# A change to a kernel

A Trainium2 kernel in raw Bass. Each change is traced through the code before it is run; then its result is given, and at the end why.

## The inputs

From the reference program:

~~~python
D_MODEL = 1024
BATCH = 1
SEQ = 256
DEPTH = 2
GRID_W = 64
CTX_LEN = 256
D_MIX = 1024
HEAD_DIM = 64
EPS = 1e-6
A_GROUPS = 4
A_WIDTH = A_GROUPS * HEAD_DIM
CHUNK = 128
B_HEADS = 8
B_KV_HEADS = 2
B_GROUP = B_HEADS // B_KV_HEADS
B_WIDTH = B_HEADS * HEAD_DIM
B_KV_WIDTH = B_KV_HEADS * HEAD_DIM
Q_BLOCK = 128
ATTN_SCALE = HEAD_DIM ** -0.5
ROPE_THETA = 10000.0
HALF_ROT = HEAD_DIM // 2
ROPE_FREQS = HALF_ROT // 2
C_HEADS = 4
C_WIDTH = C_HEADS * HEAD_DIM
M_CHUNK = 128
F_BIAS_LO = 3.0
F_BIAS_HI = 6.0
SPLIT_SIZES = (A_WIDTH, A_WIDTH, A_WIDTH,
               B_WIDTH, B_KV_WIDTH, B_KV_WIDTH, B_WIDTH,
               C_WIDTH, C_WIDTH, C_WIDTH, C_WIDTH, C_WIDTH, 4 * C_HEADS)
D_IN = 3 * A_WIDTH + 2 * B_WIDTH + 2 * B_KV_WIDTH + 5 * C_WIDTH + 4 * C_HEADS
N_MIXERS = 2
N_A_LAYERS = (DEPTH + 1) // 2
N_B_LAYERS = DEPTH // 2
ATTN_SCALE_2 = HEAD_DIM ** -0.5
A_DILATED = ((128, 1), (512, 4), (2048, 16))
A_N_GROUPS = 3
B_HEADS_2 = D_MODEL // HEAD_DIM
def setup_inputs(seed=0):
    out = dict(first_inputs(seed))
    for name, value in second_inputs(seed + 1).items():
        if name != "x":
            out[name + "_2"] = value
    return out
def setup_inputs(seed=0):
    import zlib
    import numpy as np
    out = dict(_drawn_inputs(seed))
    spreads = {}
    factors = {'b_ada': 4.506,
     'g_norm': 5.502,
     'b_s': 8.0,
     'g_q': 8.0,
     'g_k': 8.0,
     'g_head': 8.0,
     'norm_mix_2': 8.0,
     'norm_ffn_2': 4.813,
     'rel_bias_2': 4.696,
     'a_q_norm_2': 8.0,
     'a_k_norm_2': 8.0,
     'b_f_bias_2': 8.0,
     'b_q_norm_2': 8.0,
     'b_k_norm_2': 8.0,
     'router_group_b_2': 7.751,
     'router_expert_b_2': 8.0}
    for name, (base, spread) in spreads.items():
        noise = np.random.default_rng([zlib.crc32(name.encode()), seed]).standard_normal(out[name].shape)
        drawn = base * np.exp(spread * noise) if base else spread * noise
        out[name] = __import__('jax').numpy.asarray(drawn.astype(out[name].dtype))
    for name, factor in factors.items():
        out[name] = (out[name] * factor).astype(out[name].dtype)
    return out
~~~

## The kernel

This version passes the check below. Parts that the changes do not touch are left out, as marked.

~~~python
from contextlib import ExitStack
import numpy as np
import concourse.bass as bass
from concourse import mybir
F32 = mybir.dt.float32
F32R = mybir.dt.float32r
ALU = mybir.AluOpType
ACT = mybir.ActivationFunctionType
AX = mybir.AxisListType
D = 1024
KB = D // 128
T = 4
# ... lines 13 to 27 left out
PLACES = ((0,), (0, 1), (1,), (1,))
# ... lines 29 to 46 stand in the diff
UNITS_BLOCK1 = 20
def max_steps(group):
    t0, blocks, _ = group
# ... lines 50 to 53 left out
        for half in range(2):
# ... lines 55 to 57 left out
    for n, (lo, hi) in enumerate(CHUNKS):
# ... lines 59 to 65 left out
    for n, (lo, hi) in enumerate(CHUNKS):
# ... lines 67 to 73 left out
    for half in range(2):
# ... lines 75 to 91 left out
def build(nc, A, out):
    es = ExitStack()
    with es:
        def sb(name, cols, rows=128):
            return es.enter_context(nc.sbuf_tensor(name, [rows, cols], F32))[:, :]
# ... lines 97 to 101 left out
        XT = sb("XT", KB * 512).rearrange("p (k n) -> p k n", k=KB)
# ... lines 103 to 116 left out
        XP = split("XP", 2 * KB * 256, q_at).rearrange("p (s k n) -> p s k n", s=2, k=KB)
        HP = split("HP", 2 * 1024, acc_at).rearrange("p (s n) -> p s n", s=2)
        gr_at = nc.sbuf_base
        GRf = sb("GR", 2 * D)
        GR = GRf.rearrange("p (s d) -> p s d", s=2)
# ... lines 122 to 124 left out
        K = sb("K", NK)
        VA, VB, VD = sb("VA", NVA), sb("VB", 48), sb("VD", 96)
        vrows = Qf[:, 4000:4384]
        silu_c = sb("silu_c", 40)
        M1 = sb("M1", 96).rearrange("p (l s j) -> p l s j", l=2, s=2)
        M2 = sb("M2", 96).rearrange("p (l j) -> p l j", l=2)
        A1 = sb("A1", 32).rearrange("p (l s j) -> p l s j", l=2, s=2)
        A2 = sb("A2", 32).rearrange("p (l s j) -> p l s j", l=2, s=2)
        GQK = sb("GQK", 2 * 128).rearrange("p (l d) -> p l d", l=2)
        GH = sb("GH", 512).rearrange("p (l d) -> p l d", l=2)
        BG = sb("BG", 32).rearrange("p (l d) -> p l d", l=2)
# ... lines 136 to 142 stand in the diff
        E = Ef.rearrange("p (a n) -> p a n", a=2)
        small = sb("small", 1000)
# ... lines 145 to 158 left out
        ps = es.enter_context(nc.psum_tensor("ps", [128, 4096], F32))[:, :]
        hankel = nc.dram_tensor("hankel", [2, 3, 48, HANKEL], F32).ap()
        def bank(b, lo=0, hi=512):
            return ps[:, b * 512 + lo:b * 512 + hi]
        ident = K[:, K_ID:K_ID + 128]
        ones = K[:, K_ONE:K_ONE + 128]
        tri = [K[:, K_U:K_U + 128], K[:, K_L:K_L + 128]]
# ... lines 166 to 174 left out
        LF, LI, BB, Z = sm(32), sm(32), sm(64), sm(32)
# ... lines 176 to 186 left out
        def S(name):
            if name not in sem:
                sem[name] = es.enter_context(nc.semaphore(name))
            return sem[name]
# ... lines 191 to 194 left out
        for name in ("const_in", "rows_in", "rows_late", "x_in", "oh_in", "chain_dve", "chain_act", "pe_freed", "dve_freed",
                     "vec_T", "vec_cols", "silu_e", "silu_done", "ada_sums", "ada_cols", "mods_done",
                     "sq_sum", "xs", "xs_T", "xt_act", "xt_dve", "proj", "evict", "a2d", "d2a", "p2d", "d2p",
# ... lines 198 to 206 stand in the diff
                self.n = {}
            def up(self, name, k=1):
                self.n[name] = self.n.get(name, 0) + k
                return self.n[name]
# ... lines 211 to 213 left out
        for it in items:
            flat += [it + item for item in MOE_ITEMS] if it[0] == "moe" else [it]
        index = {}
        for n, it in enumerate(flat):
# ... lines 218 to 223 left out
        for n, it in enumerate(flat):
# ... lines 225 to 241 left out
        for n, it in enumerate(flat):
# ... lines 243 to 282 left out
        def ada_index(l, ch):
            return ADA_ORDER.index((l, ch))
# ... lines 285 to 288 left out
        def ada_cols_at(a):
            return bank(7 - a % 2 if a < 4 else 7, 8 * a, 8 * a + 8)
# ... lines 291 to 298 left out
        PM = GR[:, 1, 512:1024].rearrange("p (n t j) -> p n t j", n=2, t=2)
# ... lines 300 to 374 left out
        NCUM = split("NCUM", 384, q_at + 4 * 4608)
        CUM = Qf[:, 4992:5024].rearrange("p (t h) -> p t h", t=2)
        R = Pf[:, 12288:13056]
# ... lines 378 to 380 left out
        FL = Z
# ... lines 382 to 405 left out
        ident_r, causal, both = rounded[:, 0:128], [rounded[:, 128:256], rounded[:, 256:384]], rounded[:, 384:400]
# ... lines 407 to 424 left out
        def forget_chunks():
            return [(kind, 1024 * a + 512 * h, (FQT[:, 4 * h:4 * h + 4, :], FKT[:, 4 * h:4 * h + 4, :],
                                                 FV[:, :, h, 64:1088].rearrange("p t (h n) -> p t h n", h=8)[:, :, :, 0:64])[a])
                    for a, kind in enumerate("qkv") for h in range(2)]
        def pool_block2(pool):
            def low(kind, chunks, first):
                for n in range(len(chunks)):
                    for k in range(1, 8, 2):
                        q = 8 * (first + n) + k
                        w, _ = block_weights(kind, 0, chunks, k, n)
                        b = block_slot(q)
                        pool.wait_ge(S("b_hi"), q + 1)
                        nc.gpsimd.tensor_tensor(b[:, 1], w, b[:, 0].bitcast(F32), ALU.subtract
                                                ).then_inc(S("b_lo_pool"), 1)
# ... lines 439 to 449 left out
            nc.gpsimd.tensor_copy(jrev, K[:, K_J:K_J + 128]).then_inc(S("rounded"), 1)
# ... lines 451 to 466 left out
            nc.gpsimd.tensor_copy(rounded[:, 128:384], K[:, K_MU:K_MU + 256]).then_inc(S("rounded"), 1)
            nc.gpsimd.tensor_copy(both, K[:, K_H:K_H + 16]).then_inc(S("rounded"), 1)
            low("bwin", forget_chunks(), 18)
        def act_block2(act, c, link, norm, evict, from_dve, rstd_small, exponentials, row_sums, row_logs, gate_rows_out, s_):
            def split_x(n):
# ... lines 472 to 478 stand in the diff
                    q = 8 * (first + n) + k
                    w, it = block_weights(item_kind, 0, chunks, k, n)
                    if k % 4 == 0:
                        item_ready(act, it)
                    if q >= 4:
                        name, value = released_block(q - 4)
                        act.wait_ge(S(name), value)
                    s_.activation(block_slot(q)[:, 0], w, ACT.Copy).then_inc(S("b_hi"), 1)
                def transposed(dst, col):
                    for t in range(2):
                        act.wait_ge(S("p2a"), c.up("p2a"))
                        s_.activation(dst[:, :, 128 * t:128 * t + 128],
                                      bank(4 + t).rearrange("p (a n) -> p a n", a=4), ACT.Identity,
                                      scale=G2[:, col:col + 1]).then_inc(S("a2p"), 1)
# ... lines 493 to 501 left out
                for k in range(4):
                    high(0, k)
                before = None
# ... lines 505 to 510 stand in the diff
                        high(n + 1, k)
# ... lines 512 to 516 left out
                    before = (dst, gain + (kind == "k")) if kind != "v" else None
                assert before is None
            def dilated_attention():
                c.up("row_max", 12)
                for u in range(12):
                    s_.activation(PB2[:, u % 2], exponentials(u, 384), ACT.Exp).then_inc(S("probs"), 1)
            def forget_attention():
# ... lines 524 to 527 left out
                for p in range(8):
                    x = exponentials(p, 384)
                    for i in range(2):
                        for b, cols in enumerate((slice(0, 256), slice(256, 384))):
                            ins = s_.activation(PB2[:, p % 2, i, cols], x[:, i, cols], ACT.Exp,
                                                bias=CUM[:, b, 2 * p + i:2 * p + i + 1])
                    ins.then_inc(S("probs"), 1)
            def moe(i, done):
                act.wait_ge(S("x_done"), done)
                norm(LAT, lambda s: A2[:, i, 1, :], lambda s: M2[:, i, 24:32])
                first = index[("moe", i, 0, 0)]
                def high(m):
                    item_ready(act, first + m)
                    if m == 2:
                        act.wait_ge(S("px"), 8 * i + 8)
                    if m >= CONV:
# ... lines 544 to 565 stand in the diff
                    us = [(2 * (x % 2) + t, unit_moe(i, x, t)) for t in PLACES[s]]
# ... lines 567 to 589 left out
            norm(LAT, lambda s: A2[:, 1, 0, :], lambda s: M2[:, 1, 0:8], dst=XR)
# ... lines 591 to 600 stand in the diff
        def dve_block2(dve, c, link, to, tt, ts, from_act, from_pe, ada_ops, ada_cols, pending, mods, norm, row_max, split_max, columns_of, out_proj, v):
# ... lines 602 to 608 stand in the diff
                        return
                    q = 8 * (first + n) + k
                    w, _ = block_weights(item_kind, 0, chunks, k, n)
                    b = block_slot(q)
                    dve.wait_ge(S("b_hi"), q + 1)
                    tt(b[:, 1], w, b[:, 0].bitcast(F32), ALU.subtract).then_inc(S("b_lo_dve"), 1)
                    next(ops, None)
                    next(ops, None)
                low(0, 0)
                low(0, 2)
                before = None
                for n in range(len(chunks) + 1):
# ... lines 621 to 636 left out
                    if before in ("q", "k"):
# ... lines 638 to 640 left out
                        to("d2p", tt(x, x, bc(hr[:, 0:16], HD), ALU.mult))
# ... lines 642 to 647 stand in the diff
                        ada_cols()
                        a = c.up("ada") - 1
                        pending.append(("ada2", 1, mod[n // 3], a, bank(6 + a % 2, 0, 8)))
                    before = chunks[n][0]
# ... lines 652 to 657 left out
            def moe(i):
                norm(LAT, lambda s: A2[:, i, 1, :], lambda s: M2[:, i, 24:32])
                first = index[("moe", i, 0, 0)]
                def low(m):
                    dve.wait_ge(S("w_hi"), 48 * i + m + 1)
                    b = WP[:, (m + 1) % CONV]
                    tt(b[:, 1], slot(first + m), b[:, 0].bitcast(F32), ALU.subtract).then_inc(S("w_lo"), 1)
# ... lines 665 to 671 left out
                lg = R[:, 0:40].rearrange("p (t n) -> p t n", t=2)
# ... lines 673 to 677 left out
                size, key, rank, back, start = (r1(4) for _ in range(5))
                pairs, pos = r1(16), r1(4)
                assert at[0] == R_G16
                g16 = r1(32)
# ... lines 682 to 689 stand in the diff
                link(v.reduce_max(w, hot, AX.X))
                to("d2p", tt(hot, hot, bc(w, 4), ALU.is_equal))
                to("d2a", tt(p, lg[:, :, 0:4], bc(mx, 4), ALU.subtract))
                pr4 = prod.rearrange("p t (g e) -> p t g e", g=4)
                for t in range(2):
# ... lines 695 to 701 stand in the diff
                link(ts(start, rank, -1.0, op0=ALU.add))
# ... lines 703 to 708 left out
                to("groups", ts(GI, start, -1.0, 4.0))
# ... lines 710 to 716 stand in the diff
                to("d2p", tt(GR[:, 1, 512:1024].rearrange("p (m j) -> p m j", m=4), rows(bank(2, 0, 128), 4),
                             bc(pos, 128), ALU.is_equal))
# ... lines 719 to 721 left out
                first_max(v1, hot1, e4, w)
# ... lines 723 to 728 stand in the diff
                from_act()
                link(ts(e1, R[:, 48:50], 1.0, op0=ALU.add))
# ... lines 731 to 735 left out
                link(tt(ig, hot1, hot2, ALU.add))
# ... lines 737 to 751 stand in the diff
                low(2)
# ... lines 753 to 770 left out
                dve.wait_ge(S("gate_rows_sb"), c.up("gate_rows_sb"))
                name, value = conv_used(i, MOE_ITEMS.index((N_EXP - 3, 2)))
                dve.wait_ge(S(name), value)
                for t in range(2):
                    for n in range(2):
                        if t == 1:
                            dve.wait_ge(S("moe_y"), 2 * i + n + 1)
# ... lines 778 to 869 left out
            norm(LAT, lambda s: A2[:, 1, 0, :], lambda s: M2[:, 1, 0:8], dst=XR)
            split_x(2)
# ... lines 872 to 888 stand in the diff
        def pe_block2(pe, c, mm, tp, ada, norm, unit, project, from_dve, head, max_rows_transposed, row_bank, gate_rows, out_proj, gate_sets):
            gate_sets[0] = 1
            def passes(dst, x, w, start, stop_):
# ... lines 892 to 898 stand in the diff
                    pe.wait_ge(S("evict"), us[1] - 3)
                    for k in range(8):
                        q = 8 * (first + n) + k
                        pe.wait_ge(S("b_lo_pool" if k % 2 else "b_lo_dve"), q // 2 + 1)
                        b = block_slot(q)
                        for t in range(2):
                            ins = passes(bank(us[t] % 4), lambda s: YP[:, s, k, 128 * t:128 * t + 128],
                                         lambda s: b[:, s], k == 0, k == 7)
                            if k == 7:
# ... lines 908 to 913 stand in the diff
                            for t in range(2):
                                for a in range(4):
                                    ins = tp(bank(4 + t, 128 * a, 128 * a + 128),
                                             PTf[:, 512 * t + 128 * a:512 * t + 128 * a + 128])
                                ins.then_inc(S("p2a"), 1)
                            c.up("a2p", 2)
                        if k == 5 and mod and n % 3 == 0 and n > 0:
                            ada(1)
                    before = chunks[n][0]
                if mod:
                    ada(1)
                pe.wait_ge(S("evict"), c.at("proj"))
                pe.wait_ge(S("a2p"), c.at("a2p"))
            def out_part(kind, g_col):
                gate_rows([g_col])
                out_proj(kind, 0, LAT, lambda kb, t: O[:, kb, 128 * (t - 2):128 * (t - 1)])
# ... lines 930 to 969 stand in the diff
                    return WP[:, (m + 1) % CONV]
                def gate_up(x, half):
                    w = ready(x, half).rearrange("p s (k n) -> p s k n", k=4)
                    if x == 0:
                        pe.wait_ge(S("x_lo"), 2 * i + half + 1)
# ... lines 975 to 991 left out
                def down(x):
                    w = ready(x, 2).rearrange("p s (f n) -> p s f n", f=2)
                    first_, last = {0: 0, 1: 0}, {0: N_EXP - 3, 1: N_EXP - 1}
                    for t in PLACES[EXPERTS[x][0]]:
                        u = 2 * (x % 2) + t
                        pe.wait_ge(S("h_lo"), unit_moe(i, x, t))
                        for n in range(2):
# ... lines 999 to 1003 left out
                            if x == N_EXP - 1:
                                ins.then_inc(S("moe_y"), 1)
# ... lines 1006 to 1011 stand in the diff
                    transposes(x - 1)
# ... lines 1013 to 1016 left out
                for nt in range(2):
                    for n in range(2):
                        pe.wait_ge(S("yg"), 4 * i + 2 * nt + n + 1)
                        for t in range(2):
                            ins = mm(bank(2 * t + n), PMT[:, nt, t, :], YG[:, nt, 512 * n:512 * n + 512],
                                     start=(nt == 0), stop=(nt == 1))
                            if nt == 1:
                                ins.then_inc(S("y_rows"), 1)
# ... lines 1025 to 1157 left out
            for t in LAT:
                def gates_of(b):
                    item_ready(pe, n)
                    w = slot(n)[:, 0:KB * 16].rearrange("p (k n) -> p k n", k=KB)
                    for k in range(KB):
                        ins = mm(b[:, 0:16], XR[:, k, 128 * (t - 2):128 * (t - 1)], w[:, k, :],
# ... lines 1164 to 1180 stand in the diff
        def bc(ap, *shape):
            return ap.unsqueeze(len(ap.shape)).to_broadcast(list(ap.shape) + [shape[0]])
        def rows(ap, n):
            return ap.unsqueeze(1).to_broadcast([ap.shape[0], n] + list(ap.shape[1:]))
# ... lines 1185 to 1191 left out
        def _(pool):
            nc.gpsimd.memset(RELB[32:33, :], NEG).then_inc(S("chain_pool"), 1)
            pool.dma_start(RELB[0:32, :], A["rel_bias_2"]).then_inc(S("rel_in"), 16)
            pool.wait_ge(S("chain_pool"), 1)
            pool.wait_ge(S("const_in"), 16)
            nc.gpsimd.tensor_copy(ones_r, ones).then_inc(S("rounded"), 1)
# ... lines 1198 to 1202 left out
            def high(q):
                nonlocal chained
                it, w, hi, _ = win_block(q)
                if q % 4 == 0:
                    item_ready(pool, it)
                if q >= 4:
                    name, value = win_block_used(q - 4)
                    pool.wait_ge(S(name), value)
                nc.gpsimd.tensor_copy(hi, w).then_inc(S("chain_pool"), 1)
                chained += 1
# ... lines 1213 to 1224 left out
                    nc.gpsimd.tensor_scalar(e, e, 0.5, 0.5, ALU.mult, ALU.add).then_inc(S("chain_pool"), 1)
# ... lines 1226 to 1230 left out
        def _(act):
            c = Count()
            s_ = nc.scalar
            def link(ins):
                ins.then_inc(S("chain_act"), 1)
                act.wait_ge(S("chain_act"), c.up("chain_act"))
# ... lines 1237 to 1290 left out
            def from_dve():
                act.wait_ge(S("d2a"), c.up("d2a"))
# ... lines 1293 to 1406 left out
            def gate_rows_out(n):
                for s in range(n):
                    act.wait_ge(S("gate_rows"), c.up("gate_rows"))
                    s_.activation(GR[:, s, :], ps[:, 2048 + 1024 * s:3072 + 1024 * s], ACT.Copy
                                  ).then_inc(S("gate_rows_sb"), 1)
# ... lines 1412 to 1415 left out
            for t in LAT:
                s_.activation(X[:, t, :], X[:, t, :], ACT.Identity, scale=rstd[:, t:t + 1]).then_inc(S("xs"), 1)
            act_block2(act, c, link, norm, evict, from_dve, rstd_small, exponentials, row_sums, row_logs, gate_rows_out, s_)
        @block.vector
        def _(dve):
            c = Count()
            v = nc.vector
            def link(ins):
                ins.then_inc(S("chain_dve"), 1)
                dve.wait_ge(S("chain_dve"), c.up("chain_dve"))
            def to(name, ins):
                ins.then_inc(S(name), 1)
                dve.wait_ge(S(name), c.up(name))
            def tt(out_, a, b, op):
                return v.tensor_tensor(out_, a, b, op)
# ... lines 1431 to 1433 left out
            def from_act():
                dve.wait_ge(S("a2d"), c.up("a2d"))
            def from_pe():
# ... lines 1437 to 1442 stand in the diff
            link(v.tensor_copy(VA, bank(6, 0, NVA)))
# ... lines 1444 to 1469 left out
            def ada(kind, l, ch):
                for _ in ada_ops(kind, l, ch):
                    pass
                ada_cols()
                a = c.up("ada") - 1
                pending.append((kind, l, ch, a, bank(6 + a % 2, 0, 8)))
# ... lines 1476 to 1486 left out
            def ada_copy(l, ch):
                a = ada_index(l, ch)
                dve.wait_ge(S("ada_used"), 2 * a + 2)
                to("ada_rows_sb", v.tensor_copy(ada_copy_at(a), ada_rows_at(a)))
# ... lines 1491 to 1498 stand in the diff
                    for s in range(2):
# ... lines 1500 to 1585 left out
                to("d2a", v.scalar_tensor_tensor(BB[:, 0:32], LF, -1.0, LF, ALU.mult, ALU.max))
# ... lines 1587 to 1698 left out
            def out_proj(tiles, side):
                dve.wait_ge(S("gate_rows_sb"), c.up("gate_rows_sb", len(set(side(t) for t in tiles))))
# ... lines 1701 to 1710 left out
            def block1(l):
                L = list(range(T)) if l == 0 else list(LAT)
                norm(range(T), lambda s: A1[:, l, s, :], lambda s: M1[:, l, s, 0:8], invert=(l == 1))
                if l == 0:
                    for k in range(KB):
                        dve.wait_ge(S("xt_hi"), k + 1)
                        tt(XL[:, k], XT[:, k], XH[:, k].bitcast(F32), ALU.subtract).then_inc(S("xt_lo"), 1)
                for k, (lo, hi) in enumerate(CHUNKS):
                    for kind, layer, ch in MODS_BEHIND[l].get(k, ()) if l == 1 else ():
                        ada(kind, layer, ch)
                    units = 4 if (l == 0 or CTX_LAST[k]) else 2
# ... lines 1722 to 1733 stand in the diff
                    if l == 0 and k == 0:
                        dve.wait_ge(S("rows_in"), 16 * ROWS_EARLY)
# ... lines 1736 to 1745 left out
                to("d2p", v.tensor_copy(Ef[:, 0:512], bank(4)))
# ... lines 1747 to 1826 left out
                            to("d2p", tt(VW[:, d], VX[:, tile_of(j, d)], bc(wk[:, 4 * q:4 * q + 4], 65), ALU.mult))
# ... lines 1828 to 1889 left out
        def _(pe):
            c = Count()
            mm = nc.tensor.matmul
            def tp(o, i):
                n = i.shape[0]
                return nc.tensor.transpose(o, i, ident[0:n, 0:n])
            pe.wait_ge(S("const_in"), 16)
            pe.wait_ge(S("vec_in"), 16 * 9)
            tp(bank(6, 0, 80), vrows[0:80, 0:128])
            tp(bank(6, 80, 128), vrows[0:48, 128:256])
            tp(bank(6, 128, 224), vrows[0:96, 256:384]).then_inc(S("vec_T"), 1)
            pe.wait_ge(S("vec_cols"), 1)
            def ada(sides, to=None):
                a, n = c.up("ada") - 1, c.up("ada_dve")
                pe.wait_ge(S("dve_freed"), 2 * n)
                to = bank(6 + a % 2, 0, 8) if to is None else to
                for s in range(sides):
                    for j in range(4):
                        ins = mm(to[:, 4 * s + j:4 * s + j + 1], acc[:, n % 2, s, 128 * j:128 * j + 128],
                                 ones[:, 0:1], start=True, stop=True)
                ins.then_inc(S("ada_cols"), 1)
            def ada_rows(l, ch):
                a = ada_index(l, ch)
                for half in range(2):
# ... lines 1914 to 1916 left out
                    for k in range(4):
                        ins = mm(ada_rows_at(a)[32 * k:32 * k + 32, :], silu_c[:, 4 * half + k:4 * half + k + 32], w[:, k, :],
# ... lines 1919 to 1924 stand in the diff
                    for j in range(4):
                        ins = mm(ada_cols_at(a)[:, j:j + 5:4], ada_copy_at(a)[:, 128 * j:128 * j + 128],
                                 K[:, K_SIDES:K_SIDES + 2], start=True, stop=True)
                ins.then_inc(S("ada_cols0"), 1)
# ... lines 1929 to 1971 left out
            def from_dve(n=1):
                pe.wait_ge(S("d2p"), c.up("d2p", n))
# ... lines 1974 to 2045 left out
            def gate_rows(cols):
                for s, col in enumerate(cols):
                    for k in range(KB):
                        ins = mm(ps[:, 2048 + 1024 * s + 128 * k:2048 + 1024 * s + 128 * k + 128],
                                 col[:, k:k + 1].to_broadcast([128, 128]), ident, start=True, stop=True)
                    ins.then_inc(S("gate_rows"), 1)
# ... lines 2052 to 2062 left out
            def block1(l):
# ... lines 2064 to 2067 left out
                for k, (lo, hi) in enumerate(CHUNKS):
# ... lines 2069 to 2071 left out
                    for t in range(T) if l == 1 else ():
                        r = (lo, hi) if (l == 0 or t >= 2) else CTX_LAST[k]
# ... lines 2074 to 2084 stand in the diff
                    mm(bank(7, 16 * d, 16 * d + 16), tri[d], LF[:, 16 * d:16 * d + 16], start=True, stop=True)
                mm(bank(7, 32, 64), ones, LF, start=True, stop=True).then_inc(S("p2d"), 1)
# ... lines 2087 to 2096 left out
                ins.then_inc(S("p2d"), 1)
# ... lines 2098 to 2102 left out
                ins.then_inc(S("p2d"), 1)
                tp(bank(7, 64, 192)[0:32, :], Z).then_inc(S("p2d"), 1)
                from_dve()
                mm(bank(5, 0, 32), zmax.to_broadcast([32, 128]), ident[0:32, 0:32], start=True, stop=True
                   ).then_inc(S("p2d"), 1)
# ... lines 2108 to 2188 left out
def constants():
# ... lines 2190 to 2199 left out
    for t in range(2):
        s = 128 * t + i
        for half, at in ((0, s // 64), (1, s % 64)):
# ... lines 2203 to 2206 left out
            k[:, lo:lo + 16], k[:, lo + 16:lo + 32] = -np.sin(angle), np.sin(angle)
# ... lines 2208 to 2213 stand in the diff
    for i in (0, 64):
# ... lines 2215 to 2244 left out
~~~

## The check

Each version is built for the chip and then run in the instruction-level simulator with its race detector on. The run must end, and the outputs must be finite and agree with the reference within bounds. A version can fail by a data race, a semaphore race, a deadlock, NaN or inf, wrong values, a read of memory that it has not written, or a refusal by the build. The simulator fills memory that was never written with NaN and refuses most reads of bytes that still belong to an earlier tile.

## Change 1, to the kernel above

~~~diff
--- before.py
+++ after.py
@@ -29,18 +29,17 @@
 EXPERTS = [(s, e) for e in range(4) for s in (1, 0, 2, 3)]
 MOE_UNITS = [(x, t) for x, (s, _) in enumerate(EXPERTS) for t in PLACES[s]]
 MOE_ITEMS = [(0, 0), (0, 1)] + [it for x in range(1, N_EXP) for it in ((x, 0), (x, 1), (x - 1, 2))] + [(N_EXP - 1, 2)]
-R_HOT, R_G16 = 72, 192
-PERMUTED = (0, 1, 2, 3, 4, 5, 7, 6)
+R_HOT, R_G16, R_LOGITS = 72, 192, 256
 CHUNKS = [(3072, 3344), (1024, 1536), (512, 1024), (0, 512), (2048, 2560), (2560, 3072), (1536, 2048)]
 CTX_LAST = [(3328, 3344), (1280, 1536), None, None, (2304, 2560), (2560, 2816), None]
 VC, VCC, VC2, VG, VNM, VNF, VBS = 0, 8, 16, 24, 40, 56, 72
 NVA = 80
-K_ID, K_J, K_U, K_L, K_MU, K_ML, K_ONE, K_COS, K_SIN, K_W4, K_EPS, K_D1, K_D2, K_D3, K_H, K_SIDES = \
-    0, 128, 256, 384, 512, 640, 768, 896, 1024, 1152, 1156, 1157, 1165, 1168, 1192, 1208
-NK = 1210
+K_ID, K_J, K_U, K_L, K_MU, K_ML, K_ONE, K_COS, K_SIN, K_W4, K_EPS, K_D1, K_D2, K_D3, K_H, K_SIDES, K_SUM = \
+    0, 128, 256, 384, 512, 640, 768, 896, 1024, 1152, 1156, 1157, 1165, 1168, 1192, 1208, 1210
+NK = 1230
 HANKEL = 384
 DILATION = ((128, 1), (512, 4), (2048, 16))
-MODS_BEHIND = ({0: (('ada', 0, 4), ('ada', 0, 5)), 1: (('ada', 1, 0),), 2: (('ada', 1, 1),), 3: (('ada', 1, 2),), 4: (('ada', 1, 3),), 5: (('ada', 1, 4), ('ada', 1, 5))},
+MODS_BEHIND = ({0: (('ada', 0, 4), ('ada', 0, 5)), 1: (('ada', 1, 0),), 2: (('ada', 1, 1), ('ada', 1, 2)), 3: (('ada', 1, 3),), 4: (('ada', 1, 4), ('ada', 1, 5))},
                {0: (('ada2', 0, 3),), 1: (('ada2', 0, 4),), 2: (('ada2', 0, 5),), 3: (('ada2', 0, 6),), 4: (('ada2', 0, 7),), 5: (('ada2', 0, 8),), 6: (('ada2', 0, 9),)})
 MODS_DURING = ((0, 1, 2), (10, 11))
 GROUPS = ([(2, 4, 0), (2, 4, 1), (0, 2, 0), (0, 2, 1)], [(2, 4, 0), (2, 4, 1)])
@@ -136,7 +135,8 @@
         G2 = sb("G2", 4)
         FB = sb("FB", 16)
         RB = sb("RB", 40).rearrange("p (l d) -> p l d", l=2)
-        RW = sb("RW", 2 * KB * 20).rearrange("p (l k d) -> p l k d", l=2, k=KB)
+        RWf = sb("RW", 2 * KB * 20 + 16)
+        RW = RWf[:, 0:2 * KB * 20].rearrange("p (l k d) -> p l k d", l=2, k=KB)
         RELB = sb("RELB", 48, rows=33)
         WS = sb("WS", 2 * 4 * 128).rearrange("p (l g q) -> p l g q", l=2, g=4)
         Ef = sb("E", 2 * 768)
@@ -198,9 +198,9 @@
                      "p2a", "a2p", "x_done", "row_scores", "row_max", "row_sum", "row_log", "max_rows", "max_T", "shift_rows", "scores", "probs",
                      "pv", "o_used", "ones_in", "rounded", "gate_rows", "gate_rows_sb", "yT", "yT_act", "yT_dve", "outp", "hk_ps", "hk_sb", "hk_out", "hk_in",
                      "moe_gu", "moe_exp", "moe_hid", "moe_T", "moe_hT", "w_hi", "w_lo", "w_used", "h_lo", "x_hi", "x_lo",
-                     "out_done", "chain_pool", "gf_in", "rel_in", "moe_dve", "vec_in", "ada_used", "ada_rows_sb", "ada_cols0", "x_in_0", "x_in_1", "x_in_2", "x_in_3",
+                     "out_done", "chain_pool", "gf_in", "rel_in", "moe_dve", "vec_in", "ada_used", "ada_rows_sb", "ada_sums_done", "ada_cols0", "x_in_0", "x_in_1", "x_in_2", "x_in_3",
                      "bz_tanh", "bz_silu", "zm_exp", "b_hi", "b_lo_dve", "b_lo_pool", "b_used", "y_hi", "y_lo", "gains", "xt_hi", "xt_lo", "win_lo", "win_used",
-                     "groups", "perm_T", "perm_T_sb", "px", "px_act", "px_dve", "moe_y", "yg", "y_rows"):
+                     "groups", "perm_T", "perm_T_sb", "px", "px_act", "px_dve", "lf_abs", "lf_ln", "lf", "cums", "cums_sb", "moe_y", "yg", "y_rows", "logits_T", "logits_sb"):
             S(name)
         class Count:
             def __init__(self):
@@ -472,7 +472,7 @@
                 act.wait_ge(S("xt_act"), 4 * n)
                 act.wait_ge(S("xt_dve"), 4 * n)
                 s_.activation(YP[:, 0], XR, ACT.Copy).then_inc(S("y_hi"), 1)
-            def qkv(item_kind, chunks, first, gain):
+            def qkv(item_kind, chunks, first, gain, beside=None):
                 def high(n, k):
                     if n == len(chunks):
                         return
@@ -505,6 +505,8 @@
                 for n, (kind, _, dst) in enumerate(chunks):
                     for k in range(4, 8):
                         high(n, k)
+                    if n == 0 and beside:
+                        beside()
                     if before is not None:
                         transposed(*before)
                     for k in range(3):
@@ -544,22 +546,26 @@
                         name, value = conv_used(i, m - CONV)
                         act.wait_ge(S(name), value)
                     s_.activation(WP[:, (m + 1) % CONV, 0], slot(first + m), ACT.Copy).then_inc(S("w_hi"), 1)
-                gate_rows_out(1)
-                for n in (8, 2):
+                def exponential(n):
                     from_dve()
                     s_.activation(R[:, 48:48 + n], R[:, 48:48 + n], ACT.Exp).then_inc(S("a2d"), 1)
-                act.wait_ge(S("perm_T"), i + 1)
-                s_.activation(GR[:, 1, 0:512], bank(6), ACT.Copy).then_inc(S("perm_T_sb"), 1)
-                high(0)
-                for k in range(0, KB, 2):
-                    act.wait_ge(S("px"), 8 * i + PERMUTED.index(k) + 1)
-                    s_.activation(XT[:, k, 0:256], bank(k, 0, 256), ACT.Identity, scale=A2[:, i, 1, k:k + 1],
-                                  bias=M2[:, i, 24 + k:25 + k]).then_inc(S("px_act"), 1)
-                for half in range(2):
+                def sorted_tokens(half):
+                    for k in range(4 * half, 4 * half + 4, 2):
+                        act.wait_ge(S("px"), 8 * i + k + 1)
+                        s_.activation(XT[:, k, 0:256], bank(k, 0, 256), ACT.Identity, scale=A2[:, i, 1, k:k + 1],
+                                      bias=M2[:, i, 24 + k:25 + k]).then_inc(S("px_act"), 1)
                     act.wait_ge(S("px_act"), 4 * i + 2 * half + 2)
                     act.wait_ge(S("px_dve"), 4 * i + 2 * half + 2)
                     ks = slice(4 * half, 4 * half + 4)
                     s_.activation(XP[:, 0, ks], XT[:, ks, 0:256], ACT.Copy).then_inc(S("x_hi"), 1)
+                exponential(8)
+                gate_rows_out(1)
+                exponential(2)
+                sorted_tokens(0)
+                high(0)
+                sorted_tokens(1)
+                act.wait_ge(S("perm_T"), i + 1)
+                s_.activation(GR[:, 1, 0:512], bank(2), ACT.Copy).then_inc(S("perm_T_sb"), 1)
                 high(1)
                 high(2)
                 for x, (s, _) in enumerate(EXPERTS):
@@ -591,10 +597,11 @@
             split_x(5)
             for t in range(2):
                 evict(FL[:, 16 * t:16 * t + 16], lambda b: b[:, 0:16])
-            from_dve()
-            link(s_.activation(BB[:, 0:32], BB[:, 0:32], ACT.Exp, scale=-1.0))
-            s_.activation(BB[:, 0:32], BB[:, 0:32], ACT.Ln, bias=ones[:, 0:1]).then_inc(S("a2d"), 1)
-            qkv("bwin", forget_chunks(), 18, 2)
+            def log_sigmoid():
+                act.wait_ge(S("lf_abs"), 1)
+                link(s_.activation(BB[:, 0:32], BB[:, 0:32], ACT.Exp, scale=-1.0))
+                s_.activation(BB[:, 0:32], BB[:, 0:32], ACT.Ln, bias=ones[:, 0:1]).then_inc(S("lf_ln"), 1)
+            qkv("bwin", forget_chunks(), 18, 2, log_sigmoid)
             forget_attention()
             gate_rows_out(1)
             moe(1, 6)
@@ -602,7 +609,7 @@
             def split_x(n):
                 dve.wait_ge(S("y_hi"), n)
                 tt(YP[:, 1], XR, YP[:, 0].bitcast(F32), ALU.subtract).then_inc(S("y_lo"), 1)
-            def qkv(item_kind, chunks, first, mod=None):
+            def qkv(item_kind, chunks, first, mod=None, beside={}):
                 ops = iter(())
                 def low(n, k):
                     if n == len(chunks):
@@ -642,6 +649,8 @@
                     low(n, 6)
                     low(n + 1, 0)
                     low(n + 1, 2)
+                    if n in beside:
+                        beside[n]()
                     if mod and n % 3 == 2:
                         for _ in ops:
                             pass
@@ -682,8 +691,10 @@
                 c44 = pairs.rearrange("p (g h) -> p g h", g=4)
                 pos2 = pos.rearrange("p (n t) -> p n t", n=2)
                 W4 = K[:, K_W4:K_W4 + 4]
+                dve.wait_ge(S("logits_T"), i + 1)
+                to("logits_sb", v.tensor_copy(R[:, R_LOGITS:R_LOGITS + 256], bank(0, 0, 256)))
                 from_pe()
-                link(tt(lg, bank(0, 0, 64).rearrange("p (t n) -> p t n", t=2)[:, :, 0:20], rows(RB[:, i, :], 2), ALU.add))
+                link(tt(lg, bank(1, 0, 64).rearrange("p (t n) -> p t n", t=2)[:, :, 0:20], rows(RB[:, i, :], 2), ALU.add))
                 link(v.reduce_max(mx, lg[:, :, 0:4], AX.X))
                 link(tt(hot, lg[:, :, 0:4], bc(mx, 4), ALU.is_equal))
                 link(tt(hot, hot, rows(W4, 2), ALU.mult))
@@ -695,7 +706,7 @@
                     link(tt(pr4[:, t], lg[:, t, 4:20].rearrange("p (g e) -> p g e", g=4), bc(hot[:, t], 4), ALU.mult))
                     link(v.reduce_sum(e4[:, t], pr4[:, t].rearrange("p g e -> p e g"), AX.X))
                 from_pe()
-                link(v.tensor_copy(size, bank(1, 0, 4)))
+                link(v.tensor_copy(size, bank(3, 0, 4)))
                 link(v.scalar_tensor_tensor(key, size, 4.0, W4, ALU.mult, ALU.add))
                 link(tt(c44, rows(key, 4), bc(key, 4), ALU.is_gt))
                 link(v.reduce_sum(rank, c44, AX.X))
@@ -710,7 +721,7 @@
                 link(tt(c44, rows(back, 4), bc(back, 4), ALU.is_gt))
                 link(tt(c44, c44, rows(size, 4), ALU.mult))
                 link(v.reduce_sum(start, c44, AX.X))
-                link(tt(q, bank(1, 4, 12).rearrange("p (t g) -> p t g", t=2), rows(start, 2), ALU.add))
+                link(tt(q, bank(3, 4, 12).rearrange("p (t g) -> p t g", t=2), rows(start, 2), ALU.add))
                 link(tt(q, q, hot, ALU.mult))
                 link(v.reduce_sum(pos2[:, 0, :], q, AX.X))
                 link(ts(pos2[:, 1, :], pos2[:, 0, :], -128.0, op0=ALU.add))
@@ -723,6 +734,17 @@
                 link(v.scalar_tensor_tensor(e4, hot1, NEG, e4, ALU.mult, ALU.add))
                 first_max(v2, hot2, e4, w)
                 to("d2a", tt(R[:, 48:50], v2, v1, ALU.subtract))
+                def sorted_tokens(half):
+                    for k in range(4 * half + 1, 4 * half + 4, 2):
+                        dve.wait_ge(S("px"), 8 * i + k + 1)
+                        v.tensor_scalar(XT[:, k, 0:256], bank(k, 0, 256), A2[:, i, 1, k:k + 1], M2[:, i, 24 + k:25 + k],
+                                        ALU.mult, ALU.add).then_inc(S("px_dve"), 1)
+                    dve.wait_ge(S("x_hi"), 2 * i + half + 1)
+                    ks = slice(4 * half, 4 * half + 4)
+                    tt(XP[:, 1, ks], XT[:, ks, 0:256], XP[:, 0, ks].bitcast(F32), ALU.subtract).then_inc(S("x_lo"), 1)
+                sorted_tokens(0)
+                low(0)
+                sorted_tokens(1)
                 link(tt(q, hot, rows(back, 2), ALU.mult))
                 link(v.reduce_sum(place, q, AX.X))
                 link(tt(q, rows(W4, 2), bc(place, 4), ALU.is_equal))
@@ -737,15 +759,6 @@
                 g4 = g16.rearrange("p (t s e) -> p t s e", t=2, s=4)
                 link(tt(g4[:, 0], bc(q[:, 0], 4), rows(ig[:, 0], 4), ALU.mult))
                 to("d2p", tt(g4[:, 1], bc(q[:, 1], 4), rows(ig[:, 1], 4), ALU.mult))
-                low(0)
-                for k in range(1, KB, 2):
-                    dve.wait_ge(S("px"), 8 * i + PERMUTED.index(k) + 1)
-                    v.tensor_scalar(XT[:, k, 0:256], bank(k, 0, 256), A2[:, i, 1, k:k + 1], M2[:, i, 24 + k:25 + k],
-                                    ALU.mult, ALU.add).then_inc(S("px_dve"), 1)
-                for half in range(2):
-                    dve.wait_ge(S("x_hi"), 2 * i + half + 1)
-                    ks = slice(4 * half, 4 * half + 4)
-                    tt(XP[:, 1, ks], XT[:, ks, 0:256], XP[:, 0, ks].bitcast(F32), ALU.subtract).then_inc(S("x_lo"), 1)
                 low(1)
                 from_pe()
                 link(ts(GT, bank(7, 0, 32), 0.5))
@@ -872,17 +885,19 @@
             dve.wait_ge(S("evict"), c.up("evict", 2))
             f = FL.rearrange("p (t h) -> p t h", t=2)
             link(tt(f, f, rows(FB, 2), ALU.add))
-            to("d2a", v.scalar_tensor_tensor(BB[:, 0:32], FL, -1.0, FL, ALU.mult, ALU.max))
-            from_act()
-            link(v.tensor_scalar(LF, FL, 0.0, -1.0, ALU.min, ALU.mult))
-            to("d2p", tt(LF, LF, BB[:, 0:32], ALU.add))
-            from_pe()
-            link(v.tensor_copy(CUM, bank(6, 384, 416).rearrange("p (t h) -> p t h", t=2)))
-            link(v.memset(NCUM.bitcast(F32), 0.0))
-            cums = bank(6, 0, 384)[0:16, :]
-            link(v.tensor_copy(NCUM[0:16, :], cums))
-            to("d2p", tt(NCUM[32:48, :], cums, NCUM[0:16, :].bitcast(F32), ALU.subtract))
-            qkv("bwin", forget_chunks(), 18)
+            to("lf_abs", v.scalar_tensor_tensor(BB[:, 0:32], FL, -1.0, FL, ALU.mult, ALU.max))
+            def log_sigmoid():
+                dve.wait_ge(S("lf_ln"), 1)
+                link(v.tensor_scalar(LF, FL, 0.0, -1.0, ALU.min, ALU.mult))
+                to("lf", tt(LF, LF, BB[:, 0:32], ALU.add))
+            def sums_of_log_sigmoid():
+                dve.wait_ge(S("cums"), 1)
+                link(v.tensor_copy(CUM, bank(6, 384, 416).rearrange("p (t h) -> p t h", t=2)))
+                link(v.memset(NCUM.bitcast(F32), 0.0))
+                cums = bank(6, 0, 384)[0:16, :]
+                link(v.tensor_copy(NCUM[0:16, :], cums))
+                to("cums_sb", tt(NCUM[32:48, :], cums, NCUM[0:16, :].bitcast(F32), ALU.subtract))
+            qkv("bwin", forget_chunks(), 18, beside={0: log_sigmoid, 2: sums_of_log_sigmoid})
             forget_attention()
             out_proj(LAT, lambda t: 0)
             moe(1)
@@ -892,7 +907,7 @@
                 for n, (a, b) in enumerate(((0, 0), (0, 1), (1, 0))):
                     ins = mm(dst, x(a), w(b), start=(start and n == 0), stop=(stop_ and n == 2))
                 return ins
-            def qkv(item_kind, chunks, first, mod=False):
+            def qkv(item_kind, chunks, first, mod=False, beside={}):
                 before = None
                 for n in range(len(chunks)):
                     us = [c.up("proj") - 1 for _ in range(2)]
@@ -908,6 +923,8 @@
                                 ins.then_inc(S("proj"), 1)
                         if k < 7:
                             ins.then_inc(S("b_used"), 1)
+                        if k == 2 and n in beside:
+                            beside[n]()
                         if k == 5 and before in ("q", "k"):
                             from_dve()
                             pe.wait_ge(S("a2p"), c.at("a2p"))
@@ -930,40 +947,47 @@
             def moe(i):
                 norm(LAT)
                 first = index[("moe", i, 0, 0)]
+                for r in range(2):
+                    for j in range(4):
+                        at = 20 * (KB * i + 4 * r + j)
+                        ins = mm(bank(0, 0, 256)[32 * j:32 * j + 32, :], RWf[:, at:at + 32], XT[:, 4 * r + j, 256:512],
+                                 start=(r == 0), stop=(r == 1))
+                ins.then_inc(S("logits_T"), 1)
+                mm(bank(2, 0, 128), ones, tri[0], start=True, stop=True)
+                pe.wait_ge(S("logits_sb"), i + 1)
                 for t in range(2):
-                    for k in range(KB):
-                        ins = mm(bank(0, 32 * t, 32 * t + 20), XT[:, k, 256 + 128 * t:384 + 128 * t], RW[:, i, k, :],
-                                 start=(k == 0), stop=(k == KB - 1))
+                    ins = mm(bank(1, 32 * t, 32 * t + 20), R[:, R_LOGITS + 128 * t:R_LOGITS + 128 * t + 128],
+                             K[:, K_SUM:K_SUM + 20], start=True, stop=True)
                 ins.then_inc(S("p2d"), 1)
-                mm(bank(2, 0, 128), ones, tri[0], start=True, stop=True)
-                gate_rows([M2[:, i, 40:48]])
                 hot = [R[:, R_HOT + 4 * t:R_HOT + 4 * t + 4] for t in range(2)]
                 from_dve()
-                for o, terms in ((bank(1, 0, 4), ((ones, 0), (ones, 1))), (bank(1, 4, 8), ((tri[0], 0),)),
-                                 (bank(1, 8, 12), ((ones, 0), (tri[0], 1)))):
+                for o, terms in ((bank(3, 0, 4), ((ones, 0), (ones, 1))), (bank(3, 4, 8), ((tri[0], 0),)),
+                                 (bank(3, 8, 12), ((ones, 0), (tri[0], 1)))):
                     for n, (a, t) in enumerate(terms):
                         ins = mm(o, a, hot[t], start=(n == 0), stop=(n + 1 == len(terms)))
                 ins.then_inc(S("p2d"), 1)
+                gate_rows([M2[:, i, 40:48]])
                 from_dve()
-                pe.wait_ge(S("gate_rows_sb"), 3 + 2 * i + 2)
-                for n in range(2):
-                    for t in range(2):
-                        ins = tp(bank(6, 256 * n + 128 * t, 256 * n + 128 * t + 128), PM[:, n, t, :])
-                ins.then_inc(S("perm_T"), 1)
-                for k in PERMUTED:
-                    if k == 6:
-                        pe.wait_ge(S("perm_T_sb"), i + 1)
+                for k in range(KB):
+                    if k == 4:
+                        pe.wait_ge(S("gate_rows_sb"), 3 + 2 * i + 2)
                     for t in range(2):
                         ins = mm(bank(k, 0, 256).rearrange("p (n j) -> p n j", n=2), XS[:, 2 + t, 128 * k:128 * k + 128],
                                  PM[:, :, t, :], start=(t == 0), stop=(t == 1))
                     ins.then_inc(S("px"), 1)
-                from_dve()
-                pe.wait_ge(S("px_dve"), 4 * i + 4)
+                pe.wait_ge(S("px_act"), 4 * i + 2)
                 for n in range(2):
                     for t in range(2):
-                        ins = mm(bank(7, 16 * n, 16 * n + 16), PM[:, n, t, :], R[:, R_G16 + 16 * t:R_G16 + 16 * t + 16],
-                                 start=(t == 0), stop=(t == 1))
-                ins.then_inc(S("p2d"), 1)
+                        ins = tp(bank(2, 256 * n + 128 * t, 256 * n + 128 * t + 128), PM[:, n, t, :])
+                ins.then_inc(S("perm_T"), 1)
+                def sorted_gates():
+                    from_dve()
+                    pe.wait_ge(S("px_dve"), 4 * i + 4)
+                    for n in range(2):
+                        for t in range(2):
+                            ins = mm(bank(7, 16 * n, 16 * n + 16), PM[:, n, t, :],
+                                     R[:, R_G16 + 16 * t:R_G16 + 16 * t + 16], start=(t == 0), stop=(t == 1))
+                    ins.then_inc(S("p2d"), 1)
                 def ready(x, part):
                     m = MOE_ITEMS.index((x, part))
                     pe.wait_ge(S("w_lo"), 48 * i + m + 1)
@@ -1006,6 +1030,7 @@
                     if x < N_EXP - 1:
                         ins.then_inc(S("w_used"), 1)
                 gate_up(0, 0)
+                sorted_gates()
                 gate_up(0, 1)
                 for x in range(1, N_EXP):
                     gate_up(x, 0)
@@ -1164,17 +1189,18 @@
                                  start=(k == 0), stop=(k == KB - 1))
                     return ins
                 unit(gates_of)
-            from_dve()
-            for lo in (0, 128):
-                mm(bank(6, lo, lo + 128)[0:16, :], LF[:, 0:16], tri[0], start=True, stop=True)
-            mm(bank(6, 256, 384)[0:16, :], LF[:, 0:16], ones, start=True, stop=False)
-            mm(bank(6, 256, 384)[0:16, :], LF[:, 16:32], tri[0], start=False, stop=True)
-            mm(bank(6, 384, 400), tri[0], LF[:, 0:16], start=True, stop=True)
-            mm(bank(6, 400, 416), ones, LF[:, 0:16], start=True, stop=False)
-            mm(bank(6, 400, 416), tri[0], LF[:, 16:32], start=False, stop=True).then_inc(S("p2d"), 1)
-            from_dve()
+            def sums_of_log_sigmoid():
+                pe.wait_ge(S("lf"), 1)
+                for lo in (0, 128):
+                    mm(bank(6, lo, lo + 128)[0:16, :], LF[:, 0:16], tri[0], start=True, stop=True)
+                mm(bank(6, 256, 384)[0:16, :], LF[:, 0:16], ones, start=True, stop=False)
+                mm(bank(6, 256, 384)[0:16, :], LF[:, 16:32], tri[0], start=False, stop=True)
+                mm(bank(6, 384, 400), tri[0], LF[:, 0:16], start=True, stop=True)
+                mm(bank(6, 400, 416), ones, LF[:, 0:16], start=True, stop=False)
+                mm(bank(6, 400, 416), tri[0], LF[:, 16:32], start=False, stop=True).then_inc(S("cums"), 1)
             pe.wait_ge(S("y_lo"), 2)
-            qkv("bwin", forget_chunks(), 18)
+            qkv("bwin", forget_chunks(), 18, beside={1: sums_of_log_sigmoid})
+            pe.wait_ge(S("cums_sb"), 1)
             forget_attention()
             out_part("bwout", M2[:, 1, 16:24])
             moe(1)
@@ -1437,6 +1463,7 @@
                 dve.wait_ge(S("p2d"), c.up("p2d"))
             link(v.memset(hs, 1.0))
             link(v.memset(NH, 0.0))
+            link(v.memset(RWf[:, 2 * KB * 20:2 * KB * 20 + 16], 0.0))
             link(v.memset(silu_c, 0.0))
             dve.wait_ge(S("const_in"), 16)
             dve.wait_ge(S("vec_T"), 1)
@@ -1491,8 +1518,9 @@
             def ada_sums(flushes, chunks):
                 dve.wait_ge(S("ada_cols0"), flushes)
                 for l, ch in chunks:
-                    link(tt(M1[:, l, :, 4 * ch:4 * ch + 4], ada_cols_at(ada_index(l, ch)).rearrange("p (s j) -> p s j", s=2),
-                            rows(VB[:, l * 24 + 4 * ch:l * 24 + 4 * ch + 4], 2), ALU.add))
+                    ins = tt(M1[:, l, :, 4 * ch:4 * ch + 4], ada_cols_at(ada_index(l, ch)).rearrange("p (s j) -> p s j", s=2),
+                             rows(VB[:, l * 24 + 4 * ch:l * 24 + 4 * ch + 4], 2), ALU.add)
+                to("ada_sums_done", ins)
             def mods(kind, l):
                 ada_cols()
                 if kind == "ada":
@@ -1722,12 +1750,12 @@
                     if k == 6 and l == 1:
                         ada_cols()
                         to("d2p", v.memset(gtmp[:, 0:1], 0.0))
-                    before = [it[1:] for it in MODS_BEHIND[0].get(k - 1, ())] if l == 0 else []
-                    for it in before:
+                    before = [[it[1:] for it in MODS_BEHIND[0].get(k - n, ())] if l == 0 else [] for n in (1, 2)]
+                    for it in before[0]:
                         ada_copy(*it)
                     dve.wait_ge(S("evict"), c.up("evict", units))
-                    if before:
-                        ada_sums(4 + k, before)
+                    if before[1]:
+                        ada_sums(3 + k, before[1])
                     if k == 6 and l == 0:
                         mods("ada", 1)
                         to("d2p", v.memset(gtmp[:, 0:1], 0.0))
@@ -1919,6 +1947,9 @@
                                  start=(half == 0), stop=(half == 1))
                     ins.then_inc(S("ada_used"), 1)
             def ada_row_cols(chunks):
+                flushes = c.up("flushes") - 1
+                if flushes > 4:
+                    pe.wait_ge(S("ada_sums_done"), flushes)
                 for l, ch in chunks:
                     a = ada_index(l, ch)
                     pe.wait_ge(S("ada_rows_sb"), a + 1)
@@ -2074,11 +2105,13 @@
                         if r:
                             unit(lambda b: project(b, t, its, r[0] - lo, r[1] - lo, hi - lo))
                     if l == 0:
-                        if k > 0:
-                            ada_row_cols([it[1:] for it in MODS_BEHIND[0][k - 1]])
+                        if k > 1:
+                            ada_row_cols([it[1:] for it in MODS_BEHIND[0][k - 2]])
                         for it in MODS_BEHIND[0].get(k, ()):
                             ada_rows(*it[1:])
-                    for _ in MODS_BEHIND[1].get(k, ()) if l == 1 else ():
+                    if l == 1 and k > 0:
+                        ada(1)
+                    if l == 1 and k == 6:
                         ada(1)
                 from_dve()
                 for d in range(2):
@@ -2208,6 +2241,8 @@
     k[:, K_W4:K_W4 + 4] = (4, 3, 2, 1)
     k[:, K_EPS] = EPS
     for j in range(4):
+        k[32 * j:32 * j + 20, K_SUM:K_SUM + 20] = np.eye(20)
+    for j in range(4):
         k[32 * j, K_SIDES] = k[32 * j + 8, K_SIDES + 1] = 1
     for h in range(16):
         k[h, K_H + h] = k[32 + h, K_H + h] = 1
~~~

### Trace

1. The hunks, in order.
- Constants: PERMUTED goes; R_LOGITS=256; K_SUM=1210, NK 1210→1230; MODS_BEHIND[0] regrouped from 2,1,1,1,1,2 to 2,1,2,1,2.
- RWf: 16 extra columns.
- Semaphores: eight new names.
- Scalar: qkv takes `beside`; the MoE routing part is reordered; log-sigmoid moves into qkv.
- Vector: qkv takes `beside`; logits are copied out of bank 0; sums move to bank 3; `sorted_tokens` moves earlier; log-sigmoid moves; `ada_sums` signals.
- Tensor: logits by four column tiles in bank 0, then bank 1; counts in bank 3; gate_rows later; px in natural order; transposes in bank 2; `sorted_gates` between gate_up(0, 0) and gate_up(0, 1); sums of log-sigmoid in qkv; ada flushes one chunk later in both layers.
- memset of RWf's tail; K_SUM identities.

2. Is RWf read in bounds? `at = 20 * (KB * i + 4 * r + j)` peaks at 20·15=300, and 300+32=332 ≤ 336. Columns 320 to 335 are zeroed by `link(v.memset(RWf[:, 2 * KB * 20:...], 0.0))` at the Vector start, far ahead of a MoE that waits on Vector semaphores. Elsewhere the twelve surplus columns hold the next block's weights, which are finite. Closed.

3. Do the four groups in bank 0 disturb each other? For r=0, j=0..3 all have start=True, before r=1 accumulates. The Trainium skill (PSUM) makes the cleared region bank × quadrant, and the outputs `[32*j:32*j+32]` are four different quadrants. These are column tiles, not row tiles (K=128). Closed.

4. Is the sum right? Partition 32j+e of bank 0 holds expert e's partial over k=j and k=4+j. `K_SUM` has eye(20) at rows 32j..32j+19 and zero rows elsewhere, so the second matmul gives [token, expert] and drops the surplus. K covers columns 1210 to 1229. R is 768 wide; the printed r1 allocations end at 192+32=224, and logits take 256..511. Both reads of R wait `logits_sb` ≥ i+1. Closed.

5. Banks 0 to 3 in the MoE. Bank 0: Vector copies it before `logits_sb`, and px k=0 comes after later d2p waits. Bank 1: Vector reads lg before the hot d2p; px k=1 follows. Bank 3: size and q are read before PM's d2p; px k=3 follows it. Bank 2: tri counts are read by the instruction that makes PM and raises d2p. Bank 2 again: transposes wait `px_act` ≥ 4i+2; Scalar handles k=0 then k=2, so both reads have ended. Closed.

6. Banks 4 and 5: gate_rows fills them and Scalar copies them. px k=4 waits `gate_rows_sb` ≥ 3+2i+2, and k<4 does not touch them. Scalar's new order exp(8), gate rows, exp(2) meets Vector's two d2a signals, and PE issues gate_rows after only the hot d2p. No cycle.

7. Can gate_up(0,0) overwrite banks still being read? It now runs after x_lo ≥ 2i+1, when only k=0..3 need have been read and bank 2 may hold the transposes. Its output lines are left out. `2 * (x % 2) + t` gives units 0 and 1 for x=0, which points to banks 0 and 1, both evacuated. For x=1 the only unit is 2; its first weights are m=2, `low(2)` needs Scalar's `high(2)`, and that stands after the bank 2 copy. So removing PE's perm_T_sb wait leaves bank 2 and PMT ordered through w_hi and w_lo. Closed, as far as the printed lines reach.

8. Does the gate_up/Vector interleave hang? Vector: sorted_tokens(0), low(0), sorted_tokens(1), gates, low(1), from_pe. Scalar: sorted_tokens(0), high(0), sorted_tokens(1), copy, high(1). PE issues px and transposes, then gate_up(0,0) needs w_lo 48i+1, then sorted_gates needs g4's d2p and px_dve 4i+4. Vector reaches g4 without the p2d of sorted_gates. px_act=4i+2 needs px and, before it on Scalar, exp(8), gate rows and exp(2), none of which needs what PE issues after its px_act wait. Bank 7 is free once px_dve is 4i+4. Closed.

9. Log-sigmoid counters. Removed: one d2a and its Scalar wait, one a2d and its wait, two d2p and two waits, one p2d and its wait. All pair up. Vector raises lf_abs before qkv; Scalar serves it at n=0 after high(0,7), raising lf_ln; Vector waits at n=0 after low(1,2). Those lows need high(1,0..2), issued after Scalar's beside, which waits only lf_abs. PE waits lf at n=1, k=2. Vector waits cums at n=2, already sent. No cycle.

10. Bank 6 during that qkv: projections use `us[t] % 4`, transposes 4 and 5, and mod is false, so no ada. Bank 6 is unused there. NCUM and CUM formerly survived the whole qkv, so a write at n=2 lands in space qkv does not write. PE waits cums_sb before the scores, which should order Scalar's CUM bias; its wait lines are left out. Whether other scratch shares LF or BB is not printed.

11. Layer 0 flushes. PE at k flushes key k-2: k=2 takes key 0, k=6 takes key 4, all keys present. Vector waits `ada_sums(3 + k)`: 5 at k=2, matching four flushes before. The sixth flush waits ada_sums_done ≥ 5. Is that reachable? It needs one ada_sums call per early flush; those calls are left out. The alternating early banks `7 - a % 2 if a < 4` fit one each. At later k, the sum waited for belongs to Vector's k-1, which needs PE's flush at k-1: no cycle.

12. Do row and copy buffers last the longer lag? a=4,5 at k=0; 6 at k=1; 7,8 at k=2; 9; 10,11. PE may write 6 while 4 and 5 are uncopied, then 7,8 with 6 pending: three live at most. Copies likewise: 6 may be copied while 4,5 await their flush. With three rotating places 4,5,6 / 7,8 / 9 / 10,11 never clash; with two, 6 would overwrite 4 and race. `ada_rows_at` and `ada_copy_at` are left out. The 2,1,2,1,2 grouping keeps exactly three live, which fits three places.

13. Layer 1: PE calls ada at k=1..6 plus once more at 6, seven in all as before. Vector at k runs the new ops, then waits for key k-1's columns, which PE makes after projecting k; Scalar evicts those units. PE's ada for key k waits `dve_freed`, following Vector's read of key k-2 from the same bank. At k=6 Vector waits for key 6 and then sends d2p; PE makes both adas before from_dve. Closed.

14. No printed line shows a failure. The riskiest new access is the PE write of row a=6 while a=4 is uncopied, resting on an unprinted buffer choice that the grouping supports; next comes the ada_sums_done count. The riskiest visible reuse, bank 2, is closed by `pe.wait_ge(S("px_act"), 4 * i + 2)` and by high(2) following the copy. A pass is expected, with a data race as the main alternative.

Verdict before the run: it passes the check (chance of passing: 72 in 100).

### Result

The version passed the check. It also gave the right result on a Trainium2 chip.

## Why change 1 passed

A near version failed with a data race:

~~~text
PsumBankConflict: PSUM bank conflict (core 0): PE WRITE(ps) and the earlier DVE READ(ps) both use PSUM bank 7, partitions 0-31, and nothing orders them: the earlier instruction is DVE instruction #62 and engine PE is only synchronized with DVE instructions through #60.
Prior Instruction I-3739 : DVE TensorTensor wait:S[chain_dve]>=31 out=[dt.float32@M1_set+20:[[96, 128], [24, 2], [1, 4]]] in=[dt.float32@ps_set+3624:[[4096, 128], [1, 8]], dt.float32@VB_set+20:[[48, 128], [0, 2], [1, 4]]] op=AluOpType.add  update:S[chain_dve]++1
[cut]
~~~

From that version to this one:

~~~diff
--- before.py
+++ after.py
@@ -199,5 +199,5 @@
                      "pv", "o_used", "ones_in", "rounded", "gate_rows", "gate_rows_sb", "yT", "yT_act", "yT_dve", "outp", "hk_ps", "hk_sb", "hk_out", "hk_in",
                      "moe_gu", "moe_exp", "moe_hid", "moe_T", "moe_hT", "w_hi", "w_lo", "w_used", "h_lo", "x_hi", "x_lo",
-                     "out_done", "chain_pool", "gf_in", "rel_in", "moe_dve", "vec_in", "ada_used", "ada_rows_sb", "ada_cols0", "x_in_0", "x_in_1", "x_in_2", "x_in_3",
+                     "out_done", "chain_pool", "gf_in", "rel_in", "moe_dve", "vec_in", "ada_used", "ada_rows_sb", "ada_sums_done", "ada_cols0", "x_in_0", "x_in_1", "x_in_2", "x_in_3",
                      "bz_tanh", "bz_silu", "zm_exp", "b_hi", "b_lo_dve", "b_lo_pool", "b_used", "y_hi", "y_lo", "gains", "xt_hi", "xt_lo", "win_lo", "win_used",
                      "groups", "perm_T", "perm_T_sb", "px", "px_act", "px_dve", "lf_abs", "lf_ln", "lf", "cums", "cums_sb", "moe_y", "yg", "y_rows", "logits_T", "logits_sb"):
@@ -1519,6 +1519,7 @@
                 dve.wait_ge(S("ada_cols0"), flushes)
                 for l, ch in chunks:
-                    link(tt(M1[:, l, :, 4 * ch:4 * ch + 4], ada_cols_at(ada_index(l, ch)).rearrange("p (s j) -> p s j", s=2),
-                            rows(VB[:, l * 24 + 4 * ch:l * 24 + 4 * ch + 4], 2), ALU.add))
+                    ins = tt(M1[:, l, :, 4 * ch:4 * ch + 4], ada_cols_at(ada_index(l, ch)).rearrange("p (s j) -> p s j", s=2),
+                             rows(VB[:, l * 24 + 4 * ch:l * 24 + 4 * ch + 4], 2), ALU.add)
+                to("ada_sums_done", ins)
             def mods(kind, l):
                 ada_cols()
@@ -1947,4 +1948,7 @@
                     ins.then_inc(S("ada_used"), 1)
             def ada_row_cols(chunks):
+                flushes = c.up("flushes") - 1
+                if flushes > 4:
+                    pe.wait_ge(S("ada_sums_done"), flushes)
                 for l, ch in chunks:
                     a = ada_index(l, ch)
~~~

The weakest place is PSUM bank 7 in layer 0. `ada_cols_at` puts every a ≥ 4 there: a=5 in columns 40 to 47, a=6 in columns 48 to 55. Different columns do not help; the Trainium skill's PSUM page makes two engines collide per bank and quadrant.

Before the change, PE at k flushed key k-1 after `pe.wait_ge(S("ada_rows_sb"), a + 1)`. Vector copied that key at its own k, after the previous key's sums at k-1, so this wait also covered those sums.

The change flushes key k-2. At k=3 PE flushes a=6, whose copy stands at Vector's k=2 before `ada_sums` reads a=4 and a=5. The copy's wait no longer covers those reads. The near version's message shows this: DVE #62 reads `ps_set+3624`, which is 3584+40, and writes `M1_set+20`, so it is the sum for a=5; PE knows DVE only through #60, likely the copy of a=6. The PE write is likely a=6's.

The passing version raises `to("ada_sums_done", ins)` once per call, and PE runs `if flushes > 4: pe.wait_ge(S("ada_sums_done"), flushes)`. The sixth flush has flushes=5 and waits for the fifth sums, at Vector's k=2. Of PE's flushes those sums need only the fifth, and the evictions that Vector waits for before them belong to k=2, so no cycle forms.

The trace in hindsight. The forecast was right. Step 11 decided it: it checked that the wait for `ada_sums_done` ≥ 5 can be met, but never set down which access it protects, the sums' read of bank 7 against the next flush. Step 14 ranked the row buffers first; the near run failed at bank 7, which step 14 does not name; the `ada_sums_done` wait that guards it came second there, and only for its count.

Steps 11 (early `ada_sums` calls), 12 (three places), 13 (what `dve_freed` follows and Vector's lagged ops), 10 (scratch sharing) and 7 (unit banks) rested on left-out lines. The pass settles these doubts for the simulator, and the result reports a right run on a chip.

To carry over. When a PSUM flush is delayed by one loop trip, recheck whether the wait that covered the previous reader of the same bank still comes after that reader in its engine's order, even where the columns differ.
